# A change to a kernel

A Trainium2 kernel in raw Bass. Each change is traced through the code before it is run; then its result is given, and at the end why.

## The inputs

From the reference program:

~~~python
D_MODEL = 1024
BATCH = 1
SEQ = 256
DEPTH = 2
GRID_W = 64
CTX_LEN = 256
HEAD_DIM = 64
MIX_WIDTH = D_MODEL
A_HEADS = 6
A_KV = 2
A_WINDOW = 128
A_BLOCK = 128
B_HEADS = 4
B_KV = 2
B_BLOCK = 128
C_HEADS = 6
NA_KH = 8
NA_KW = 16
D_FF = 2816
ROPE_THETA = 10000.0
EPS = 1e-6
N_MOD = 9
NEG = -1e30
KV_WIDTHS = (A_KV, A_KV, B_KV, B_KV, C_HEADS, C_HEADS)
W_IN_COLS = MIX_WIDTH + sum(KV_WIDTHS) * HEAD_DIM
DEPTH_2 = 1
RWKV_HEADS = 8
RWKV_HEAD_DIM = 64
RWKV_DIM = RWKV_HEADS * RWKV_HEAD_DIM
RWKV_W_LORA = 64
RWKV_A_LORA = 64
RWKV_G_LORA = 128
RWKV_GN_EPS = 64e-5
MLA_HEADS = 8
MLA_Q_LORA = 256
MLA_KV_LORA = 128
MLA_NOPE_DIM = 64
MLA_ROPE_DIM = 32
MLA_V_DIM = 64
MLA_DIM = MLA_HEADS * MLA_V_DIM
ROPE_BASE = 10000.0
DIFF_HEADS = 4
DIFF_QK_DIM = 64
DIFF_V_DIM = 2 * DIFF_QK_DIM
DIFF_DIM = DIFF_HEADS * DIFF_V_DIM
REL_BUCKETS = 32
REL_MAX_DISTANCE = 128
CONV_WIDTH = 3
N_BRANCHES = 3
Q_BLOCK = 128
NORM_EPS = 1e-6
MLA_COLS = MLA_Q_LORA + MLA_KV_LORA + MLA_ROPE_DIM
def setup_inputs(seed=0):
    out = dict(first_inputs(seed))
    for name, value in second_inputs(seed + 1).items():
        if name != "x":
            out[name + "_2"] = value
    return out
def setup_inputs(seed=0):
    import zlib
    import numpy as np
    out = dict(_drawn_inputs(seed))
    spreads = {}
    factors = {'norm_ffn1': 8.0,
     'norm_mix': 8.0,
     'q_norm_glob': 8.0,
     'k_norm_glob': 8.0,
     'sink_win': 8.0,
     'rpb_nbr': 8.0,
     'norm_ffn2': 8.0,
     'b_gate_2': 2.699,
     'rwkv_w2_2': 38.654,
     'rwkv_a0_2': 5.447,
     'rwkv_k_k_2': 22.506,
     'rwkv_k_a_2': 3.374,
     'rwkv_ln_w_2': 16.006,
     'rwkv_ln_b_2': 36.051,
     'mla_q_norm_2': 8.0,
     'mla_kv_norm_2': 7.249,
     'diff_subln_2': 12.447,
     'ffn_conv_b_2': 13.861,
     'norm_ffn_2': 5.307}
    for name, (base, spread) in spreads.items():
        noise = np.random.default_rng([zlib.crc32(name.encode()), seed]).standard_normal(out[name].shape)
        drawn = base * np.exp(spread * noise) if base else spread * noise
        out[name] = jnp.asarray(drawn.astype(out[name].dtype))
    for name, factor in factors.items():
        out[name] = (out[name] * factor).astype(out[name].dtype)
    return out
~~~

## The kernel

This version passes the check below. Parts that the changes do not touch are left out, as marked.

~~~python
import numpy as np
import concourse.bass as bass
from concourse import mybir
from concourse.alu_op_type import AluOpType as ALU
F32 = mybir.dt.float32
F32R = mybir.dt.float32r
I32 = mybir.dt.int32
ACT = mybir.ActivationFunctionType
AX = mybir.AxisListType
P = 128
D = 1024
KC = D // P
S = 256
T = 2 * S
# ... lines 15 to 22 left out
NBR_ROWS = 4
NBR_COLS = 64
NBR_DR = 2 * NBR_ROWS - 1
# ... lines 26 to 56 left out
def q_columns():
    base = {"win": 0, "glob": 6 * HD, "nbr": 10 * HD}
    cols = []
    for c in range(QCHUNKS):
        for s in range(2):
            g, h, _, _ = head_at(c, s)
            cols += [base[g] + h * HD + d for d in range(HD)]
    return cols
# ... lines 65 to 188 left out
ADA_TILES = 16
ADA_PANELS = 36
# ... lines 191 to 193 left out
def phases():
# ... lines 195 to 206 left out
    for p in out:
        p.offset, p.first, p.first_ada = at, g, j
# ... lines 209 to 213 left out
PHASES, STREAM_SIZE = phases()
PHASE = {p.name: p for p in PHASES}
def panel_array(name, inp):
    def tiles(w, cols=None):
        w = np.asarray(w)
        if cols is not None:
            w = w[:, cols]
# ... lines 221 to 225 left out
    def wide(w, cols, width):
        w = np.asarray(w)[:, cols]
# ... lines 228 to 231 left out
    if kind == "ada":
        w = np.asarray(inp["w_ada"][l])
        rows = w.reshape(KC, P, NMOD, KC, P)[:, :, 0:2].transpose(3, 1, 0, 2, 4).reshape(ADA_FIRST, P, ADA_TILES, P)
        cols = w.reshape(D, ADA_PANELS, 2, P).transpose(1, 3, 2, 0).reshape(ADA_PANELS, P, ADA_TILES, P)
        return np.concatenate([rows, cols[ADA_FIRST:]], 0) if l == 0 else cols
# ... lines 237 to 340 left out
class Engine:
    def __init__(self, nc, queue, name):
        self.q, self.sem, self.n, self.seen = queue, nc.alloc_semaphore(name), 0, {}
    def after(self, *marks):
        for m in marks:
            if m is None:
                continue
            if isinstance(m, list):
                self.after(*m)
                continue
            sem, value = m
            if self.seen.get(sem.name, 0) < value:
                self.q.wait_ge(sem, value)
                self.seen[sem.name] = value
    def do(self, instruction):
        self.n += 1
        instruction.then_inc(self.sem, 1)
        return (self.sem, self.n)
    def last(self):
        return (self.sem, self.n) if self.n else None
class Count:
    def __init__(self, base, step=0, reg=None):
        self.base, self.step, self.reg = base, step, reg
    def plus(self, n):
        v = self.base + n
        return v if self.reg is None else self.reg * self.step + v
    def of(self, table):
        v = table[self.base]
        return v if self.reg is None else self.reg * (table[self.base + self.step] - v) + v
    def static(self):
        return self.reg is None
    def times(self, n):
        return Count(self.base * n, self.step * n, self.reg)
class Stream:
    def __init__(self, nc, e, source, buffers):
# ... lines 376 to 379 left out
        self.s_lo = nc.alloc_semaphore("weights_lo_done")
# ... lines 381 to 384 left out
        self.slot, self.there, self.before = {}, {}, {}
        held, count = [None, None], [0, 0]
        def place(kind, n, slot):
# ... lines 388 to 391 left out
            held[slot] = (self.s_ada if kind == "ada" else self.s_lo, n + 1)
# ... lines 393 to 396 left out
        odd_end = PHASE["rwkv_in"].first
        for ph in PHASES:
            for k in range(ph.n):
                place("own", ph.first + k, 0 if ph.ada and not (k == 1 and k in ph.ada) else (k + (ph.first > odd_end)) % 2)
                if k in ph.ada:
                    place("ada", ph.first_ada + ph.ada_below(k), 1)
    def load(self, kind, n, k, offset, tiles):
        sp, size = self.nc.sync, P * tiles * P
        slot = self.slot[kind][n.base]
        before = self.before[kind][n.base]
        if before is not None:
            values = [b[1] if b else None for b in self.before[kind]]
            sp.wait_ge(before[0], n.of(values))
        at = k.times(size).plus(offset)
        sp.dma_start(self.raw[slot][:, 0:tiles * P], self.source[bass.ds(at, size)].rearrange("(p n) -> p n", p=P))\
            .then_inc(self.s_raw[slot], 16)
    def load_first(self, j, dst):
        size = P * ADA_TILES * P
        self.nc.sync.dma_start(dst, self.source[j * size:(j + 1) * size].rearrange("(p n) -> p n", p=P))\
            .then_inc(self.s_first[j], 16)
    def first_weights(self, j):
        return self.raw[j // 4][:, 512 * (j % 4):512 * (j % 4) + 512]
    def load_first_weights(self, j):
        at = PHASES[0].offset + j * P * 512
        self.nc.sync.dma_start(self.first_weights(j), self.source[at:at + P * 512].rearrange("(p n) -> p n", p=P))\
            .then_inc(self.s_part[j], 16)
    def load_rest(self, second_block):
        def ada_panel(ph, k, step):
            if k.base in ph.ada:
                j = Count(ph.first_ada + ph.ada_below(k.base), step, k.reg)
                self.load("ada", j, j, 0, ADA_TILES)
        before = None
        for ph in PHASES:
            body = UP_BODY if ph.ada and ph.n == FC else 2
            step = ph.ada_below(2 + body) - ph.ada_below(2)
            def panel(k):
                if ph is not PHASES[0] or not k.static() or k.base > 1:
                    self.load("own", Count(ph.first + k.base, k.step, k.reg), k, ph.offset, ph.tiles)
                if k.base > 0:
                    ada_panel(ph, Count(k.base - 1, k.step, k.reg), step)
                elif before is not None:
                    ada_panel(before, Count(before.n - 1), 0)
            lead = min(ph.n, 2 + (body > 2))
            loops = (ph.n - lead) // body if ph.n >= 6 else 0
            while any((k - 1 in ph.ada) != (k - 1 - body in ph.ada) for k in range(lead + body, lead + body * loops)):
                loops -= 1
            for k in range(lead if loops else ph.n):
                panel(Count(k))
            if ph.name == "rwkv_in":
                second_block()
            if loops:
                with self.nc.sync.Fori(0, loops) as i:
                    for k in range(body):
                        panel(Count(lead + k, body, i))
                for k in range(lead + body * loops, ph.n):
                    panel(Count(k))
            before = ph
    def panels_done(self, name):
        return PHASE[name].first + PHASE[name].n
    def split(self, ph, j):
        a, v = self.e.A.q, self.e.V.q
        s = Count(ph.first + j.base, j.step, j.reg)
        raw, to, n = self.raw[self.slot["own"][s.base]], s.base % 2, ph.tiles * P
        a.wait_ge(self.s_raw[self.slot["own"][s.base]], s.of(self.there["own"]))
        if not s.static() or s.base >= 2:
            a.wait_ge(self.s_pe, s.plus(-1))
        a.activation(self.hi[to][:, 0:n], raw[:, 0:n], ACT.Copy).then_inc(self.s_hi, 1)
        v.wait_ge(self.s_hi, s.plus(1))
        v.tensor_tensor(self.lo[to][:, 0:n], raw[:, 0:n], self.hi[to][:, 0:n].bitcast(F32),
                        ALU.subtract).then_inc(self.s_lo, 1)
    def split_piece(self, ph, k, piece):
        a, v = self.e.A, self.e.V
        g = ph.first + k
        slot, to, half = self.slot["own"][g], g % 2, ph.tiles * P // 2
        cols = slice(half * (piece // 2), half * (piece // 2) + half)
        if piece == 0:
            a.q.wait_ge(self.s_raw[slot], self.there["own"][g])
            if g >= 2:
                a.q.wait_ge(self.s_pe, g - 1)
            self.first_half = a.do(a.q.activation(self.hi[to][:, cols], self.raw[slot][:, cols], ACT.Copy))
        elif piece == 2:
            a.q.activation(self.hi[to][:, cols], self.raw[slot][:, cols], ACT.Copy).then_inc(self.s_hi, 1)
        else:
            if piece == 1:
                v.after(self.first_half)
            else:
                v.q.wait_ge(self.s_hi, g + 1)
            r = v.q.tensor_tensor(self.lo[to][:, cols], self.raw[slot][:, cols], self.hi[to][:, cols].bitcast(F32),
                                  ALU.subtract)
            if piece == 3:
                r.then_inc(self.s_lo, 1)
    def quarter(self, ph, i):
        size = ph.tiles * P // 4
        return slice(size * i, size * i + size)
    def split_hi(self, ph, k, i):
        a, g, cols = self.e.A, ph.first + k, self.quarter(ph, i)
        slot, to = self.slot["own"][g], g % 2
        if i == 0:
            a.q.wait_ge(self.s_raw[slot], self.there["own"][g])
            if g > 2:
                a.q.wait_ge(self.s_pe, g - 1)
            self.hi_done = []
        r = a.q.activation(self.hi[to][:, cols], self.raw[slot][:, cols], ACT.Copy)
        if i == 3:
# ... lines 501 to 517 stand in the diff
        k = PHASES.index(ph)
        after = PHASES[k + 1] if k + 1 < len(PHASES) else None
        pe = self.e.T.q
        n_groups = ph.n // ppg
        assert ph.n == n_groups * ppg
        g0 = self.groups
        def group(m):
            par = (g0 + m.base) % 2
            G = Count(g0 + m.base, m.step, m.reg)
            prev = Count(m.base - 1, m.step, m.reg)
            prevG = Count(G.base - 1, m.step, m.reg)
            prev2 = Count(m.base - 2, m.step, m.reg)
            lag2 = second and m.base >= 2
            done = Count(ph.first + m.base * ppg, m.step * ppg, m.reg)
            lag = not m.static() or m.base >= 1
            begun = opened and m.static() and m.base < 2
            def split_next(part):
                nxt = Count(m.base * ppg + part + 1, m.step * ppg, m.reg)
                if nxt.static() and nxt.base == 1 and early:
                    pass
                elif not nxt.static() or nxt.base < ph.n:
                    self.split(ph, nxt)
                elif after is not None:
                    self.split(after, Count(0))
            ends_late = late_last and m.static() and m.base == n_groups - 1
            if split_first and not ends_late:
                split_next(0)
            if lag2:
                second(prev2, par)
            if lag:
                evacuate(prev, 1 - par, prevG, done)
            if lag2:
                third(prev2, par)
            for part in range(0 if begun else ppg):
                if ends_late:
                    for piece in (0, 2, 1):
                        self.split_piece(after, 0, piece)
                elif part or not split_first:
                    split_next(part)
                panel = Count(ph.first + m.base * ppg + part, m.step * ppg, m.reg)
                pe.wait_ge(self.s_lo, panel.plus(1))
                if part == 0 and (not G.static() or G.base >= 2):
                    pe.wait_ge(self.s_ev, G.plus(-1))
                multiply(par, part, panel.base % 2).then_inc(self.s_pe, 1)
                if part == 0 and lag and middle:
                    middle(prev, 1 - par, prevG)
            if lag and finish:
                finish(prev, 1 - par, prevG)
            if m.base == 1 and name in self.rows:
                self.rows[name]()
            for k in range(m.base * ppg, m.base * ppg + ppg):
                if k in ph.ada:
                    self.ada(Count(ph.first_ada + ph.ada_below(k), step, m.reg))
        body = UP_BODY if ph.ada and ppg == 1 else 2
        rounds = (n_groups - 4) // body
        step = ph.ada_below((2 + body) * ppg) - ph.ada_below(2 * ppg)
        if loop and rounds >= 2:
            for m in range(2):
                group(Count(m))
            with self.nc.Fori(0, rounds, engines=[mybir.EngineType.PE, mybir.EngineType.Activation,
                                                  mybir.EngineType.DVE]) as i:
                for u in range(body):
# ... lines 580 to 586 left out
        done = Count(ph.first + ph.n)
# ... lines 588 to 602 left out
def build(nc, ins, out):
# ... lines 604 to 607 left out
    e.V = Engine(nc, nc.vector, "dve_done")
    e.G = Engine(nc, nc.gpsimd, "pool_done")
    pe, act, dve = e.T, e.A, e.V
# ... lines 611 to 664 left out
    st = Stream(nc, e, ins["stream"], (raw, whi, wlo))
# ... lines 666 to 684 left out
    pool = e.G
# ... lines 686 to 752 left out
    def ada_dots(j):
        slot = st.slot["ada"][j.base]
        dve.q.wait_ge(st.s_raw[slot], j.of(st.there["ada"]))
        for c in range(2):
# ... lines 757 to 759 left out
            for s, (rows, product) in enumerate(((c_row[:, :], unread), (c_ctx_psum, w))):
                col = j.times(2).plus(c)
                to = mod[:, s, col:col + 1] if j.static() else mod[:, s, bass.ds(col, 1)]
# ... lines 763 to 774 left out
    st.ada, st.rows = ada_dots, {("up1", 0): rows_first, ("up2", 0): rows_again}
# ... lines 776 to 801 left out
    last_square = [None, None]
    def add_square(c, n, count=None, weighted=None):
        k = count or Count(sq_count[0])
        par = k.base % 2
        if not k.static() or k.base >= 2:
            act.q.wait_ge(s_ss, k.plus(-1))
        src = h[:, c, 0:n]
        r = act.q.activation(prod[par][:, 0:n], src, ACT.Square)
        if weighted is not None:
            r = act.q.activation(prod[par][:, n:2 * n], src, ACT.Square, scale=weighted)
            n = 2 * n
        r.then_inc(s_sq, 1)
        dve.q.wait_ge(s_sq, k.plus(1))
        if not k.static() or k.base >= 1:
            dve.q.wait_ge(s_ss, k.plus(0))
        dve.q.tensor_tensor(ssq[:, 0:n], ssq[:, 0:n], prod[par][:, 0:n], ALU.add).then_inc(s_ss, 1)
        if count is None:
            sq_count[0] += 1
    def last_squares(n, marks, count=None, weighted=None, then=None):
        k = count or Count(sq_count[0])
        tmp = prod[k.base % 2]
        if then and weighted is None:
            st.split_hi(PHASE[then], 1, 0)
        act.q.wait_ge(s_ss, k.plus(-1))
        squared = []
        for part, mark in enumerate(marks):
            src = h[:, KC - 1, part * S:(part + 1) * S]
            act.after(mark)
            if weighted is not None:
                weighted_done = act.do(act.q.activation(tmp[:, S:2 * S], src, ACT.Square, scale=weighted))
            squared.append(act.do(act.q.activation(tmp[:, part * S:(part + 1) * S], src, ACT.Square)))
        if weighted is not None:
            squared.append(weighted_done)
            if then:
                st.split_hi(PHASE[then], 1, 0)
        last_square[:] = tmp, squared
    act.after((s_tok[0], 16))
    dve.after(act.do(act.q.activation(ssq[:, :], h[:, 0, :], ACT.Square)))
    for c in range(1, KC - 1):
        act.after((s_tok[c // 2], 16))
        add_square(c, T)
    last_squares(T, [(s_tok[3], 16)] * 2)
    act.after(loaded)
    dve.after((s_vec, 16))
    pe.after((s_vec, 16), c_ready)
    csil_row = csil[:, :, :].rearrange("p k c -> p (k c)")
    for _ in range(9):
        pe.q.matmul(banks[0][0:32, 0:S], csil[:, 0, :], csil_row, start=True, stop=True)
    split_u = {}
    def norm_scale(n, twice=False, then=None, between=None):
        parts = (1, 0) if twice else range(n // S)
        tmp, squared = last_square
        def sums(x, src, start, stop):
            for t in range(2):
                both = twice and x == 1
                m = pe.q.matmul(banks[4 + x][:, t:t + 1], src[:, x * S + t * P:x * S + (t + 1) * P], cst("ones", 1),
                                start=start and t == 0, stop=stop and t == 1 and not both)
                if both:
                    m = pe.q.matmul(banks[5][:, t:t + 1], src[:, t * P:(t + 1) * P], cst("eps", 1),
                                    start=False, stop=stop and t == 1)
            return m
# ... lines 863 to 870 stand in the diff
            r = act.do(act.q.activation(inv[:, x, :], banks[4 + x][:, 0:2], ACT.Sqrt, scale=1.0 / D,
                                        bias=cst("eps_squared" if x == 1 and twice else "eps", 1)))
            dve.after(r)
            scaled[x] = dve.do(dve.q.reciprocal(inv[:, x, :], inv[:, x, :]))
        marks = [None, None]
        if between:
            between()
        for x in parts:
            pe.after(scaled[x])
            for t in range(2):
                r = pe.q.matmul(banks[4 + x][:, t * P:(t + 1) * P], inv[:, x, t:t + 1].to_broadcast([P, P]), cst("ident"),
                                start=True, stop=True)
            marks[x] = pe.do(r)
        if then:
            st.split_hi(PHASE[then], 1, 1)
        return marks
    scaled = [None, None]
    def clear_squares(n):
        z = dve.do(dve.q.memset(ssq[:, 0:n], 0.0))
        dve.after(z)
    def root_table(function=ACT.Sqrt):
        act.do(act.q.activation(root_warm[:, :], cst("eps", 1), function))
    root_warm = sb("root_warm", [P, 1])
    def norm(streams, coeff, then, twice=False):
# ... lines 895 to 900 stand in the diff
        free = [None, None]
        narrow = 1 if streams == 2 else 2
        to_hi, to_lo = (u_hi, u_lo) if streams == 2 else u_one
        groups = [[(c, s) for s in range(streams)] for c in range(narrow)]
        groups += [[(c, 0), (c, 1)] for c in range(1, KC)] if streams == 2 else [[(c, 0), (c + 1, 0)] for c in range(2, KC, 2)]
        def columns(c, s):
            return (slice(None), c, slice(s * S, s * S + S))
        def by_two(t):
            return t.rearrange("p (a t) -> p a t", a=2)
        def wide(t, g):
            return by_two(t[:, g[0][0], 0:T]) if streams == 2 else t[:, g[0][0]:g[1][0] + 1, 0:S]
        def multiplied(g, par, slim):
            if slim:
                for i, (c, s) in enumerate(g):
                    dve.after(rd[1 if twice else s], free[par])
                    mark = dve.do(dve.q.scalar_tensor_tensor(
                        out=sil[par][:, i * S:i * S + S], in0=h[columns(c, s)], scalar=coeff(c, s)[0],
                        in1=scale_bank[s][:, 0:S], op0=ALU.mult, op1=ALU.mult))
                    yield mark
                return
            factors = by_two(bank_pairs[2][:, :])[:, :, 0:S] if streams == 2 else \
                scale_bank[0][:, 0:S].rearrange("p (o t) -> p o t", o=1).to_broadcast([P, 2, S])
            dve.after(*[x for x in rd if x])
            yield dve.do(dve.q.tensor_tensor(by_two(prod[par][:, :]), wide(h, g), factors, ALU.mult))
        def narrow_hi(g, par, marks):
            done = []
            for i, (c, s) in enumerate(g):
                act.after(marks[i], free[par])
                B = coeff(c, s)[1]
                done.append(act.do(act.q.activation(to_hi[columns(c, s)], sil[par][:, i * S:i * S + S], ACT.Identity,
                                                    bias=B if B is not None else 0.0)))
            return done
        def narrow_lo(g, par, done):
            for i, (c, s) in enumerate(g):
                dve.after(done[i])
                B = coeff(c, s)[1]
                src, high = sil[par][:, i * S:i * S + S], to_hi[columns(c, s)].bitcast(F32)
                ready[c] = dve.do(dve.q.tensor_tensor(to_lo[columns(c, s)], src, high, ALU.subtract) if B is None else
                                  dve.q.scalar_tensor_tensor(out=to_lo[columns(c, s)], in0=src, scalar=B, in1=high,
                                                             op0=ALU.add, op1=ALU.subtract))
        def wide_hi(g, par, marks):
            act.after(marks[0], free[par])
            for i, (c, s) in enumerate(g):
                A, B = coeff(c, s)
                act_done = act.do(act.q.activation(sil[par][:, i * S:i * S + S], prod[par][:, i * S:i * S + S],
                                                   ACT.Identity, scale=A, bias=B if B is not None else 0.0))
            act.after(act_done)
            return [act.do(act.q.activation(wide(to_hi, g), by_two(sil[par][:, :]), ACT.Copy))]
        def wide_lo(g, par, done):
            dve.after(done[0])
            r = dve.do(dve.q.tensor_tensor(wide(to_lo, g), by_two(sil[par][:, :]), wide(to_hi, g).bitcast(F32), ALU.subtract))
            for c, s in g:
                ready[c] = r
        before = None
        for x, g in enumerate(groups):
            par, slim = x % 2, x < narrow or (streams == 2 and x % 3 == 0)
            marks = list(multiplied(g, par, slim))
            done = (narrow_hi if slim else wide_hi)(g, par, marks)
            for c, _ in g:
                high[c] = done if len({c for c, _ in g}) == 1 else [done[-1]]
            if before:
                before[0](*before[1:])
                free[1 - par] = ready[before[1][0][0]]
            before = (narrow_lo if slim else wide_lo, g, par, done)
# ... lines 965 to 974 stand in the diff
    def mod_coeff(l, n):
        return lambda c, s: (mod_a[:, l, n, s, c:c + 1], mod_part(l, 3 * n, s)[:, c:c + 1])
    def three(dst, w, x, start, stop):
        pe.q.matmul(dst, w[0], x[0], start=start, stop=False)
        pe.q.matmul(dst, w[0], x[1], start=False, stop=False)
        return pe.q.matmul(dst, w[1], x[0], start=False, stop=stop)
    def pair_products(par, slot, x, n, ready=None):
        if ready is None:
            for b in range(2):
                for kc in range(KC):
                    r = three(banks[2 * par + b][:, 0:n], tile_of(slot, b * KC + kc), chunk_of(x, kc, 0, n),
                              kc == 0, kc == KC - 1)
            return r
        for kc in range(KC):
            r = high_first([(banks[2 * par + b][:, 0:n], tile_of(slot, b * KC + kc), n) for b in range(2)], x, kc, ready[kc])[1]
        return r
    def high_first(targets, x, kc, ready):
        high, low = ready
        n = max(t[2] for t in targets)
        parts = [(0, n)] if kc or n <= S else [(0, S), (S, n)]
        for part, (lo, hi) in enumerate(parts):
            pe.after(high[part] if len(parts) > 1 else high)
            for dst, w, width in targets:
                if lo < width:
                    end = min(hi, width)
                    moving = x[0][:, kc, lo:end]
                    pe.q.matmul(dst[:, lo:end], w[0], moving, start=kc == 0 and part == 0, stop=False)
                    pe.q.matmul(dst[:, lo:end], w[1], moving, start=False, stop=False)
        pe.after(low)
        return [pe.q.matmul(dst, w[0], x[1][:, kc, 0:width], start=False, stop=kc == KC - 1) for dst, w, width in targets]
    def tile_of(slot, t, width=P):
        return (whi[slot][:, t * P:t * P + width], wlo[slot][:, t * P:t * P + width])
    def chunk_of(pair, c, lo, hi):
        return (pair[0][:, c, lo:hi], pair[1][:, c, lo:hi])
    u = (u_hi, u_lo)
    s_sil = nc.alloc_semaphore("gate_activated")
    s_hh = nc.alloc_semaphore("hidden_hi_done")
    s_hl = nc.alloc_semaphore("hidden_lo_done")
    hidden_count = [0]
    far = Arena()
    hidden = [far.new(f"hidden_{n}", [P, FC, T], F32R) for n in ("hi", "lo")]
    far.at = 4 * APART
    hidden_s = [far.new(f"hidden_x_{n}", [P, FC, S], F32R) for n in ("hi", "lo")]
    def at(m):
        return m.plus(0)
    def finish_hidden(n, dst, sq0):
        def finish(m, par, G):
            k = Count(sq0 + m.base, m.step, m.reg)
            act.q.wait_ge(st.s_ev, G.plus(1))
            act.q.activation(dst[0][:, at(m), 0:n], prod[par][:, 0:n], ACT.Copy).then_inc(s_hh, 1)
            dve.q.wait_ge(s_hh, k.plus(1))
            dve.q.tensor_tensor(dst[1][:, at(m), 0:n], prod[par][:, 0:n],
                                dst[0][:, at(m), 0:n].bitcast(F32), ALU.subtract).then_inc(s_hl, 1)
        return finish
    def gate_up(name, n, ready, x, hidden):
        h0 = hidden_count[0]
        first = [ready] if ready else []
        def multiply(par, part, slot):
            return pair_products(par, slot, x, n, first.pop() if first else None)
        def evacuate(m, par, G, done):
            k = Count(h0 + m.base, m.step, m.reg)
            act.q.wait_ge(st.s_pe, at(done))
            if not G.static() or G.base >= 2:
                act.q.wait_ge(st.s_ev, G.plus(-1))
            act.q.activation(sil[par][:, 0:n], banks[2 * par][:, 0:n], ACT.Silu).then_inc(s_sil, 1)
            dve.q.wait_ge(s_sil, k.plus(1))
            if not k.static() or k.base >= 2:
# ... lines 1042 to 1044 left out
        st.run(name, multiply, evacuate, finish_hidden(n, hidden, h0), early=True, ahead=True, opened=not ready)
        hidden_count[0] += FC
    def down(name, n, gates, hidden, then, weight=None):
# ... lines 1048 to 1057 left out
        def evacuate(m, par, G, done):
# ... lines 1059 to 1061 left out
            if m.static() and m.base == KC - 1:
                marks = residual_parts(at(m), banks[2 * par], n, lambda s: gates(m, s), G)
                last_squares(n, marks, k, weighted, then)
                return
            residual(at(m), banks[2 * par], n, lambda s: gates(m, s)).then_inc(st.s_ev, 1)
        def square(m, par, G):
            k = Count(q0 + m.base, m.step, m.reg)
            weighted = vec[:, bass.ds(m.plus(VC.at[weight]), 1)] if weight else None
            if m.static() and m.base == KC - 2:
                root_table()
            act.q.wait_ge(st.s_ev, G.plus(1))
            add_square(at(m), n, count=k, weighted=weighted)
        st.run(name, multiply, evacuate, ppg=2, early=True, middle=square)
# ... lines 1075 to 1081 left out
    def residual_parts(m, bank, n, gate, G):
        marks = []
        for s in range(n // S):
# ... lines 1085 to 1087 left out
            if hi == n and G is not None:
                r.then_inc(st.s_ev, 1)
                marks.append((st.s_ev, G.plus(1)))
# ... lines 1091 to 1093 left out
    def mod_gate(l, n):
        def gate(m, s):
            if m.static():
# ... lines 1097 to 1110 left out
    def bias_map():
        s_pos = nc.alloc_semaphore("positions_loaded")
        pool.after(loaded, pool.last())
        pool.q.dma_start(prow[:, :], ins["pos_row"]).then_inc(s_pos, 16)
        pool.q.dma_start(pcol[:, :], ins["pos_col"]).then_inc(s_pos, 16)
        pool.after((s_pos, 32), (s_vec2, 16), (st.s_pe, PHASE[("out", L1 - 1)].first + 2))
# ... lines 1117 to 1143 left out
    def opening():
# ... lines 1145 to 1160 left out
        def weights_lo(j):
# ... lines 1162 to 1164 left out
            if j % 4 == 3:
                r.then_inc(st.s_lo, 1)
                weights[j] = (st.s_lo, j // 4 + 1)
# ... lines 1168 to 1171 left out
        def chunk_hi(j):
# ... lines 1173 to 1177 left out
            for s in range(2):
                A, B = coeff(j, s)
# ... lines 1180 to 1203 left out
        def products(panel, j):
# ... lines 1205 to 1207 left out
            for s in range(2 if by_stream else 1):
                pe.after(high[s] if by_stream else high)
                cols = slice(s * S, s * S + S) if by_stream else slice(0, T)
                for b in range(2):
                    for w in (first_hi, first_lo):
                        pe.q.matmul(banks[2 * panel + b][:, cols], w[:, panel, j, b * P:b * P + P], u_hi[:, j, cols],
                                    start=j == 0 and s == 0 and w is first_hi, stop=False)
# ... lines 1215 to 1232 left out
        chunk_hi(1)
        weights_lo(1)
        columns_begin(2)
        chunk_lo(1)
        columns_end(2)
        weights_hi(2)
        for k in range(1, KC):
            if k == 3:
                root_table(ACT.Silu)
            if k + 1 < KC:
                chunk_hi(k + 1)
                weights_lo(k + 1)
                chunk_lo(k + 1)
            if k + 2 < KC:
                weights_hi(k + 2)
            products(0, k)
            if k + 2 < KC:
                columns_begin(k + 2)
            products(1, k - 1)
            if k + 2 < KC:
                columns_end(k + 2)
            if k in (5, 6):
                for quarter in (2 * k - 10, 2 * k - 9):
                    st.split_hi(PHASES[0], 2, quarter)
            if k in (6, 7):
                for quarter in (2 * k - 12, 2 * k - 11):
                    st.split_lo(PHASES[0], 2, quarter)
        clear_squares(T)
        products(1, KC - 1)
    opening()
    for l in range(L1):
        last = l == L1 - 1
        ready = norm(2, mod_coeff(l, 0), ("up1", l)) if l else None
        gate_up(("up1", l), T, ready, u, hidden)
        if l == 0:
            mod_gates(0, 0)
            mod_scales(0, 1)
            mod_gates(0, 1)
        else:
            mod_gates(1, 1)
            mod_scales(1, 2)
            mod_gates(1, 2)
        down(("down1", l), T, mod_gate(l, 0), hidden, ("in", l))
        if l == 0:
            mod_scales(0, 2)
        ready = norm(2, mod_coeff(l, 1), ("in", l))
        qn = S if last else T
        streams_q = qn // S
        ar = Arena()
        q_at = ARENA_AT + ar.at
        qT = ar.new(f"qT{l}", [P, QCHUNKS, qn])
        k_at = ARENA_AT + ar.at
        kT = ar.new(f"kT{l}", [P, KCHUNKS, T])
        vt = ar.new(f"v{l}", [P, 4, 5 * P])
        tab = ar.new(f"tables{l}", [P, CC.at["causal"] - CC.kept])
        nbr = ar.new(f"nbr_bias{l}", [P, 6, NBR_DR + 1, NBR_COLS])
        pbuf = [ar.new(f"probs{l}_{i}", [P, 2, T]) for i in range(N_PROBS)]
        ptb = [ar.new(f"probs_t{l}_{i}", [P, 2, 4, S]) for i in range(2)]
        y_hi = nc.alloc_sbuf_tensor_at(f"y_hi{l}", [P, QCHUNKS, qn], F32R, offset=q_at)
        y_in_k = nc.alloc_sbuf_tensor_at(f"y_lo_k{l}", [P, KCHUNKS, T], F32R, offset=k_at)
        y_own = ar.new(f"y_lo{l}", [P, 3, qn], F32R)
        assert ar.at <= arena_size - (MAP_BYTES if last else 0)
# ... lines 1295 to 1306 stand in the diff
        n_nbr = 0
        for half in range(2):
            for hh in range(6):
                o = (l * 6 + hh) * NBR_DR * SKEW + NBR_COLS - 1
                src = skew[o:o + NBR_COLS * pitch].rearrange("(c n) -> c n", n=pitch)[:, 0:NBR_DR * SKEW]
                src = src.rearrange("c (r j) -> c r j", j=SKEW)[:, :, 0:NBR_COLS]
                dst = nbr[64 * half:64 * half + 64, hh, half:half + NBR_DR, :]
                pool.q.dma_start(dst, src).then_inc(s_nbr, 16)
                n_nbr += 16
        nbr_loaded = (s_nbr, n_nbr)
        if last:
            pool.q.wait_ge(st.s_ada, L1 * ADA_PANELS)
            pool.q.dma_start(vec_2[:, :], ins["vec_2"]).then_inc(s_vec2, 16)
            map_ready = bias_map()
        neg_sink = sb(f"neg_sink{l}", [P, 6])
        stat = sb(f"stat{l}", [P, 3, 4, 2])
        rms = sb(f"rms{l}", [P, 24])
        half_cols = cst("half_ones").rearrange("p (a b) -> p a b", b=64)[:, :, 0]
        squares = {("q", 3): prod[0], ("q", 4): prod[1], ("k", 1): sil[0]}
# ... lines 1326 to 1332 stand in the diff
        def next_bank():
            j = jobs_done[0] % 2
            if not inside_tile[0]:
                jobs_done[0] += 1
            pe.after(bank_free[j])
            return j, banks[6 + j]
        inside_tile, small = [False], []
        def small_job():
            inside_tile[0] = True
            yield from small.pop(0)
            inside_tile[0] = False
        def q_cols(kind):
            return qn if kind == "q" else T
        pieces = []
        def split_next():
            if pieces:
                st.split_piece(*pieces.pop(0))
        def split_begin(ph, k, order=(0, 1, 2, 3)):
            pieces.extend((ph, k, x) for x in order)
        def in_tile(i):
            kind, c = IN_TILES[i]
            n, g = q_cols(kind), in_first + i // 2
            j, bank = next_bank()
            if i % 2 == 0:
                pe.q.wait_ge(st.s_lo, g + 1)
            step = 2 if n == T else 4
            for kc in range(KC):
                r = three(bank[:, 0:n], tile_of(g % 2, (i % 2) * KC + kc), chunk_of(u, kc, 0, n), kc == 0, kc == KC - 1)
                if kc == KC - 1 and i % 2 == 1:
                    r.then_inc(st.s_pe, 1)
                elif kc == KC - 1:
                    half_done = pe.do(r)
                if kc == 1:
                    flush()
                    if i % 2 == 0:
                        split_begin(*((PHASE[("in", l)], i // 2 + 1) if i + 2 < len(IN_TILES) else (PHASE[("out", l)], 0)))
                if kc == KC // 2 - 1 and small:
                    yield from small_job()
                elif kc == KC - 2:
                    flush()
                if kc % step == step - 1:
                    split_next()
                    if n != T and i % 2 == 0:
                        split_next()
                    yield step * (0.69 if n == T else 0.36)
            waiting.append(tile_out(kind, c, n, j, bank, (st.s_pe, g + 1) if i % 2 else half_done))
        def first_tiles():
            n = [q_cols(kind) for kind, _ in IN_TILES[0:2]]
            places = [next_bank() for _ in n]
            pe.q.wait_ge(st.s_lo, in_first + 1)
            for kc in range(KC):
                first, second = high_first([(places[b][1][:, 0:n[b]], tile_of(in_first % 2, b * KC + kc), n[b])
                                            for b in range(2)], u, kc, ready[kc])
            half_done = pe.do(first)
            second.then_inc(st.s_pe, 1)
            yield KC * 0.69 * (n[0] + n[1]) / T
            for i, done in enumerate((half_done, (st.s_pe, in_first + 1))):
                waiting.append(tile_out(*IN_TILES[i], n[i], *places[i], done))
            flush()
        def tile_out(kind, c, n, j, bank, done):
            def evacuate():
                act.after(done)
                if kind == "v":
                    r = act.do(act.q.activation(v_feat[:, :], bank[:, :], ACT.Copy))
                elif (kind, c) in squares:
# ... lines 1398 to 1400 left out
                elif kind == "q":
# ... lines 1402 to 1484 left out
        def out_tile(i):
            half, m = i // 8, i % 8
            g = out_first + i // 4
            j, bank = next_bank()
            if i % 4 == 0:
                pe.q.wait_ge(st.s_lo, g + 1)
            step = 2 if qn == T else 4
            for k in range(4):
# ... lines 1493 to 1497 left out
                elif k == 3:
                    tile_done = pe.do(r)
                if k == step - 1:
                    flush()
                    if i % 4 == 0:
                        split_begin(*((PHASE[("out", l)], i // 4 + 1) if i < 12 else (PHASE[("up2", l)], 0)),
# ... lines 1504 to 1511 left out
            def evacuate():
                dve.after(done)
                gate = lambda s: mod_g[:, l, 1, s, m:m + 1]
                if half and m == KC - 1:
                    square_pending()
                    last_squares(qn, residual_parts(m, bank, qn, gate, None), then=("up2", l))
# ... lines 1518 to 1533 left out
        def program():
# ... lines 1535 to 1538 left out
            for i in range(2, len(IN_TILES)):
# ... lines 1540 to 1549 left out
                elif i == 8:
# ... lines 1551 to 1561 left out
        def fill(us):
            ahead[0] += us
            while ahead[0] > 0 and not all_heads_left[0]:
                cost = next(work)
                if cost is None:
# ... lines 1567 to 1588 left out
        def exponentials(i):
# ... lines 1590 to 1599 left out
            if stream == 0 and kind == "nbr":
                dve.after(prepared["nbr"])
                first = NBR_DR - NBR_ROWS - 2 * qt
                h0_ = 2 * (c - 5)
                bias = nbr[:, h0_:h0_ + 2, first:first + NBR_ROWS, :].rearrange("p h r c -> p h (r c)")
                left = b[:, :, 0:S]
            if bias is not None:
# ... lines 1607 to 1707 left out
        if l == 0:
            pool.q.wait_ge(st.s_pe, PHASE[("out", l)].first + PHASE[("out", l)].n)
            pool.q.dma_start(c_ctx_row[:, :], ins["c_rows"][:, 1, :]).then_inc(s_rows, 16)
        streams = 1 if last else 2
        ready = norm(streams, mod_coeff(l, 2), ("up2", l))
        hid = hidden_s if last else hidden
        gate_up(("up2", l), streams * S, ready, u if streams == 2 else u_one, hid)
# ... lines 1715 to 1718 left out
        if last:
            both_gains = sb("both_gains", [P, KC])
            dve.do(dve.q.tensor_tensor(both_gains[:, :], vcol("norm_final", 0, KC), vcol("norm_mix_2", 0, KC), ALU.mult))
        down(("down2", l), streams * S, mod_gate(l, 2), hid, "rwkv_in" if last else ("up1", 1), "norm_final" if last else None)
# ... lines 1723 to 1731 left out
    hidden_free = (st.s_pe, PHASE[("down2", L1 - 1)].first + 16)
    ready = norm(1, lambda c, s: (both_gains[:, c:c + 1], None), "rwkv_in", twice=True)
# ... lines 1734 to 1748 left out
    first = []
    def pair_multiply(par, part, slot):
        return pair_products(par, slot, u_one, S, first.pop() if first else None)
# ... lines 1752 to 1804 left out
    def side_quarter(n, q):
        name, k = side_list[n]
        g = PHASE[name].first + k
        slot, b = g % 2, q // 2
        if q == 0:
            pe.q.wait_ge(st.s_lo, g + 1)
# ... lines 1811 to 1823 left out
    def side_evac(n):
        name, k = side_list[n]
        act.q.wait_ge(st.s_pe, PHASE[name].first + k + 1)
# ... lines 1827 to 1851 left out
        elif name == "mla_in" and k == 0:
            for b in range(2):
                r = act.q.activation(cq[:, b, :], side_target(n, b), ACT.Copy)
        elif name == "mla_in":
# ... lines 1856 to 1864 left out
    def side_panels():
        for n in range(len(side_list)):
            for q in range(4):
# ... lines 1868 to 1871 left out
                if n < 16:
                    if q == 0 and n > 0:
                        st.split(PHASE[name], Count(k))
                else:
                    for piece in ((0,), (1, 2), (3,), ())[q]:
                        st.split_piece(PHASE[name], k, piece)
# ... lines 1878 to 1981 left out
    def token_sums(src, mark, bank, cols):
        pe.after(mark)
        w = int(cols.shape[1])
        for c in range(4):
            for t in range(2):
                o = (2 * c + t) * w
                z = pe.q.matmul(bank[:, o:o + w], src[:, c, t * P:(t + 1) * P], cols, start=True, stop=True)
# ... lines 1989 to 2132 left out
    for n in range(1, 6):
# ... lines 2134 to 2148 left out
        for t_, first_bank in ((Tm, 2), (TT, 4))[final:]:
            for j in range(2):
                cols = slice(512 * j, 512 * j + 512)
                level_added = dve.do(dve.q.tensor_tensor(flat4(t_[:, :, :])[:, cols], flat4(t_[:, :, :])[:, cols],
# ... lines 2153 to 2156 left out
        elif n == 2:
            angles_ready = next(turn_angles)
        elif n == 3:
            act.after(angles_ready)
            trig_done = [act.do(act.q.activation(cos_t, cos_t, ACT.Sin)), act.do(act.q.activation(sin_t, ang, ACT.Sin))]
        elif n == 4:
# ... lines 2163 to 2279 left out
    def group_norm():
# ... lines 2281 to 2285 left out
        for i in range(2):
            cols = slice(512 * i, 512 * i + 512)
            cen = dve.do(dve.q.scalar_tensor_tensor(out=yf[:, cols], in0=banks[i][:, :], scalar=-1.0 / HD,
                                                    in1=yf[:, cols], op0=ALU.mult, op1=ALU.add))
# ... lines 2290 to 2529 left out
    for i in range(len(diff_units)):
# ... lines 2531 to 2533 left out
        if builder is None:
            if next(epilogue, "over") == "over":
                builder = mla_inputs()
        if builder is not None:
# ... lines 2538 to 2543 left out
    for i in range(len(mla_units) + 3):
# ... lines 2545 to 2548 left out
        if tail is None and next(builder, "over") == "over" and i >= 3:
            gates_free.update({c: mla_ready["all"] for c in range(12, 17)})
            tail = diff_norm()
        if tail is not None:
# ... lines 2553 to 2555 left out
    assert tail is not None and next(tail, None) is None and "diff" in rwkv_out
# ... lines 2557 to 2570 left out
    def branch_evac(m, par, G, done):
# ... lines 2572 to 2577 left out
        if not m.static() or m.base >= 2:
# ... lines 2579 to 2589 left out
    first.append([([(s_hh, hidden_count[0] + c + 1)], (s_hl, hidden_count[0] + c + 1)) for c in range(KC)])
    hidden_count[0] += KC
    def wo_evac(m, par, G, done):
# ... lines 2593 to 2599 left out
        if m.base == KC // 2 - 1:
            last_squares(S, [(st.s_ev, G.plus(1))], then="up_2")
        else:
            act.q.wait_ge(st.s_ev, G.plus(1))
# ... lines 2604 to 2606 left out
    over = [pe.last(), act.last(), (st.s_pe, st.panels_done("w_o"))]
# ... lines 2608 to 2617 left out
    first.append(ready)
    def vdyn(name, m, b):
        o = VC.at[name] + b * FC + m.base
        o -= VC.kept
        return vec_2[:, o:o + 1] if m.static() else vec_2[:, bass.ds(m.reg * m.step + o, 1)]
    def up_evac(m, par, G, done):
        act.q.wait_ge(st.s_pe, at(done))
        if not m.static() or m.base >= 2:
# ... lines 2626 to 2633 left out
        dve.q.wait_ge(st.s_ev, G.plus(1))
# ... lines 2635 to 2641 left out
    def up_product(m, par):
# ... lines 2643 to 2646 left out
        if not m.static() or m.base >= 2:
# ... lines 2648 to 2668 left out
    def down2_evac(m, par, G, done):
# ... lines 2670 to 2672 left out
        if m.static() and m.base == KC - 1:
            last_squares(S, [(st.s_ev, G.plus(1))], k)
            return
    def down2_square(m, par, G):
        if m.static() and m.base == KC - 2:
            root_table()
        act.q.wait_ge(st.s_ev, G.plus(1))
# ... lines 2680 to 2702 left out
~~~

## The check

Each version is built for the chip and then run in the instruction-level simulator with its race detector on. The run must end, and the outputs must be finite and agree with the reference within bounds. A version can fail by a data race, a semaphore race, a deadlock, NaN or inf, wrong values, a read of memory that it has not written, or a refusal by the build. The simulator fills memory that was never written with NaN and refuses most reads of bytes that still belong to an earlier tile.

## Change 1, to the kernel above

~~~diff
--- before.py
+++ after.py
@@ -501,17 +501,21 @@
             r.then_inc(self.s_hi, 1)
         else:
             self.hi_done.append(a.do(r))
-    def split_lo(self, ph, k, i):
-        v, g, cols = self.e.V, ph.first + k, self.quarter(ph, i)
+    def split_lo(self, ph, k, i, v=None):
+        v, g, cols = v or self.e.V, ph.first + k, self.quarter(ph, i)
         slot, to = self.slot["own"][g], g % 2
         if i == 3:
             v.q.wait_ge(self.s_hi, g + 1)
         else:
             v.after(self.hi_done[i])
+        if v is self.e.G:
+            v.after(v.last())
         r = v.q.tensor_tensor(self.lo[to][:, cols], self.raw[slot][:, cols], self.hi[to][:, cols].bitcast(F32),
                               ALU.subtract)
         if i == 3:
             r.then_inc(self.s_lo, 1)
+        elif v is self.e.G:
+            v.do(r)
     def run(self, name, multiply, evacuate, finish=None, ppg=1, loop=True, second=None, third=None, early=False, ahead=False, middle=None,
             split_first=False, late_last=False, opened=False):
         ph = PHASE[name]
@@ -863,8 +867,9 @@
         pe.after((s_ss, sq_count[0]), loaded)
         for x in parts:
             sums(x, ssq, True, False)
+        low_engine = pool if len(parts) == 2 and not twice else dve
         if then:
-            st.split_lo(PHASE[then], 1, 0)
+            st.split_lo(PHASE[then], 1, 0, low_engine)
         for x in parts:
             pe.after(*(squared if x == 1 and twice else [squared[x]]))
             act.after(pe.do(sums(x, tmp, False, True)))
@@ -895,6 +900,7 @@
         rd = norm_scale(streams * S, twice, then)
         scale_bank = [banks[5 if twice else 4], banks[5]]
         ph = PHASE[then] if then else None
+        low_engine = pool if streams == 2 else dve
         dve.after(mods_ready[0])
         act.after(mods_ready[0])
         ready, high = [None] * KC, [None] * KC
@@ -965,10 +971,10 @@
             if ph and x in hi_at[streams]:
                 st.split_hi(ph, 1, hi_at[streams][x])
             if ph and x in lo_at[streams]:
-                st.split_lo(ph, 1, lo_at[streams][x])
+                st.split_lo(ph, 1, lo_at[streams][x], low_engine)
         before[0](*before[1:])
         if ph:
-            st.split_lo(ph, 1, 3)
+            st.split_lo(ph, 1, 3, low_engine)
         clear_squares(2 * S if twice else streams * S)
         return list(zip(high, ready))
     hi_at, lo_at = {2: {3: 2, 5: 3}, 1: {2: 2, 3: 3}}, {2: {3: 1, 6: 2}, 1: {3: 1, 4: 2}}
@@ -1295,12 +1301,14 @@
         y_lo = {5: y_in_k[:, 2, 0:qn], 6: y_in_k[:, 3, 0:qn], 7: y_in_k[:, 4, 0:qn], 4: y_in_k[:, 1, 0:qn],
                 2: y_in_k[:, 0, 0:qn], 3: y_own[:, 0, :], 0: y_own[:, 1, :], 1: y_own[:, 2, :]}
         tables[0], tables[1] = tab, CC.kept
+        in_first, out_first = PHASE[("in", l)].first, PHASE[("out", l)].first
         pool.q.wait_ge(st.s_pe, PHASE[("down1", l)].first + 16)
         s_tab = nc.alloc_semaphore(f"tables_loaded{l}")
         pool.q.dma_start(tab[:, :], ins["const"][:, CC.kept:CC.at["causal"]]).then_inc(s_tab, 16)
         tab_ready = (s_tab, 16)
         s_nbr = nc.alloc_semaphore(f"nbr_bias_loaded{l}")
         pool.q.wait_ge(*rpb_in_dram)
+        pool.after((st.s_lo, in_first + 2))
         z = [pool.do(pool.q.memset(nbr[0:64, :, NBR_DR, :], 0.0)),
              pool.do(pool.q.memset(nbr[64:128, :, 0, :], 0.0))]
         pitch = rows * SKEW - 1
@@ -1326,7 +1334,6 @@
         spread = sil[1]
         v_feat, rope_tmp = diag, prod[0][:, 0:S]
         at_tile = {x: i for i, x in enumerate(IN_TILES)}
-        in_first, out_first = PHASE[("in", l)].first, PHASE[("out", l)].first
         sink_ready = dve.do(dve.q.tensor_scalar(neg_sink[:, :], vcol(("sink", l), 0, 6), -1.0, None, ALU.mult))
         evacuated, prepared, bank_free = {}, {}, [None, None]
         jobs_done = [0]
~~~

### Trace

**Step 1. The hunks in order.**
- `split_lo` takes an optional engine. On `self.e.G` each piece first waits for that engine's last mark. Pieces 0 to 2 gain an increment of `pool_done`, and piece 3 keeps `r.then_inc(self.s_lo, 1)`. Buffers: `lo[to]`, `raw[slot]`, `hi[to]`; semaphores `s_hi`, `s_lo`.
- `norm_scale`: piece 0 goes to `pool` when `len(parts) == 2 and not twice`.
- `norm`: `low_engine = pool if streams == 2 else dve`.
- `norm`: pieces 1, 2 and 3 go to that engine.
- Layer body: `in_first, out_first` move up, and the Pool queue gains `pool.after((st.s_lo, in_first + 2))` before the `nbr` memsets.
- The old `in_first, out_first` line is removed.

**Step 2. Do both functions choose the same engine?** With streams 2 and `twice` False, `range(512 // 256)` has length 2, so both choose Pool. With streams 1, `range(1)` has length 1, so both choose DVE. In the `twice` call `parts` is `(1, 0)`, but `not twice` gives DVE, and streams is 1. The choices agree. Pool is used for `("in",0)`, `("in",1)`, `("up1",1)` and `("up2",0)`. For `("up2",1)` streams is 1, so DVE remains. The direct call in `opening` passes no engine and stays on DVE. `pool = e.G` is set before `norm_scale` is defined, so the name and the `is` test hold.

**Step 3. Operands on Pool.** All three operands lie in SBUF: `raw`, `hi` and `lo` are stream buffers, and `sp.dma_start(self.raw[slot]...` confirms it for raw. No PSUM operand appears, so the GpSimd prohibition is not met. The subtraction has two fp32 inputs of 512 columns (16 tiles × 128 / 4) and is elementwise in place of partition. Slow, but legal as far as the printed lines show.

**Step 4. Data order of the Pool pieces.** Does Pool read `hi` before ACT wrote it? Pieces 0 to 2 use `v.after(self.hi_done[i])`, marks of the ACT queue; piece 3 uses `v.q.wait_ge(self.s_hi, g + 1)`. Could it overwrite `lo[to]` while PE reads panel g-2? ACT waits `s_pe, g - 1` before quarter 0, and Pool follows ACT's mark, so PE has finished panel g-2. Does `s_lo` at piece 3 cover pieces 0 to 2? The Trainium skill's GPSIMD page warns that consecutive Pool instructions are no barrier between the Q7 cores; here `v.after(v.last())` waits for piece 2, which itself waited for piece 1. All four pieces are covered.

**Step 5. Can Pool block for ever?** For `("in", l)` the pieces are emitted in `norm`, before the wait on `down1` and before the new wait. The new wait `s_lo >= in_first + 2` asks for the increment that piece 3, earlier on the same queue, makes. For `("up2",0)` the preceding printed Pool wait is for the end of `out`, which precedes the norm anyway. No cycle is visible.

**Step 6. Who now increments `s_lo`, and in what order?** Before the change the printed increments came from one queue, DVE: `split`, `split_piece`, `split_lo`, `weights_lo`. A value therefore named a panel. With F = `ph.first`, panel F is still raised by DVE to F+1, panel F+1 by Pool to F+2, and panel F+2 by DVE to F+3. Two orders are needed.

First order, F before F+1: Pool's piece 3 waits for ACT's hi quarter 3. In `norm`, ACT emits it after `act.after(marks[...])` on DVE marks later than the panel F split. That side closes.

**Step 7. Second order, F+1 on Pool before F+2 on DVE, in the `in` phase.** `place` gives alternate slots if the phase has no `ada`: panel 0 slot 0, panel 1 slot 1, panel 2 slot 0. The load of panel 2 then waits for slot 0's previous holder, `(s_lo, n + 1)` = in_first+1, which is only panel 0. `split_piece(ph, 2, 0)` makes ACT wait `s_pe >= g - 1` = in_first+1, met by `second.then_inc(st.s_pe, 1)` in `first_tiles`. That tile waited `s_lo >= in_first + 1` only. DVE's piece 3 then waits `s_hi >= in_first + 3`, which is ACT's work. Nothing in this chain contains Pool's piece 3.

So DVE's increment for panel 2 may arrive while Pool still computes panel 1. `s_lo` would reach in_first+2 from it, and `in_tile(2)` with `pe.q.wait_ge(st.s_lo, g + 1)` = in_first+2 would start on an unfinished `wlo[1]`. The new Pool wait can be met by the same wrong increment.

**Step 8. Could another path order them?** In emission, the splits of panel 2 lie inside `in_tile(2)`, after its PE wait. But PE's wait does not hold ACT or DVE. A DVE instruction waiting for a PE product made after that wait would close it; the bodies of `tile_out` and the small jobs are left out, so such a path is not shown. The added `pool.after` holds Pool, never DVE.

**Step 9. The same question in `run`, for `("up2",0)` and `("up1",1)`.** In group 0, `nxt.base == 1 and early` skips panel 1. In group 1, `split_next(0)` splits panel 2 before the evacuation of group 0: ACT waits `s_pe >= F+1`, then DVE waits `s_hi >= F+3` and raises `s_lo`. PE needs only panel F for that.

The raw slot matters. If the phase has `ada` panels and 1 is not among them, panels 1 and 2 both take slot 0, and the load of panel 2 waits for `s_lo >= F+2`, which does order Pool first. If 1 is in `ph.ada`, panel 1 takes slot 1 and panel 2's load waits for F+1 only, leaving the pair open. With no `ada`, slots alternate and it is open as well. The list of `ada` sets is left out, so this site is conditional. Later panels come from DVE alone and raise no new question.

**Step 10. Sync waits.** `load` waits on `(s_lo, n + 1)` to refill a raw slot. For panel 1's slot the value F+2 can likewise be supplied by DVE's panel 2, permitting a refill under Pool's read. This follows from the same lost order.

**Step 11. Weighing.** Data edges within the pieces hold, no deadlock is visible and operands are legal. In ordinary timing Pool's four 512-column pieces would finish while PE works through panel F, so values would likely be right. What is lost is the single-queue order of `s_lo`: two engines count on one semaphore, and the printed lines carry no edge from Pool's increment to DVE's next one in the `in` phase. The `wait_ge(s_lo, in_first + 2)` can be met by either increment. The unseen evacuation code could supply an edge, so some chance of passing remains. The forecast is a semaphore race on `s_lo`, ahead of the data race on `wlo` or `raw` that would follow from it.

Verdict before the run: it fails with a semaphore race (chance of passing: 32 in 100).

### Result

The version failed with a semaphore race.

~~~text
SemaphoreRace: DVE (I-2490) increments semaphore 113:weights_lo_done from 40 to 41 and is not ordered after SP (I-18789)'s wait for it >= 40, which can be met by Pool (I-2344) (incremented it to 40) and also by this update: on hardware the wait may pass after either.
~~~

## Trying a fix

Steps 7 and 10 found it. With `in_first` likely 38, Pool's panel 1 raises `weights_lo_done` to 40, DVE's panel 2 to 41, and SP's refill waits for 40. DVE must wait for Pool's mark before its next increment, also in `split`, for the site in step 9.

~~~diff
--- before.py
+++ after.py
@@ -384,4 +384,5 @@
         self.groups = 0
         self.slot, self.there, self.before = {}, {}, {}
+        self.pool_low = None
         held, count = [None, None], [0, 0]
         def place(kind, n, slot):
@@ -462,4 +463,5 @@
             a.wait_ge(self.s_pe, s.plus(-1))
         a.activation(self.hi[to][:, 0:n], raw[:, 0:n], ACT.Copy).then_inc(self.s_hi, 1)
+        self.e.V.after(self.pool_low)
         v.wait_ge(self.s_hi, s.plus(1))
         v.tensor_tensor(self.lo[to][:, 0:n], raw[:, 0:n], self.hi[to][:, 0:n].bitcast(F32),
@@ -481,4 +483,5 @@
                 v.after(self.first_half)
             else:
+                v.after(self.pool_low)
                 v.q.wait_ge(self.s_hi, g + 1)
             r = v.q.tensor_tensor(self.lo[to][:, cols], self.raw[slot][:, cols], self.hi[to][:, cols].bitcast(F32),
@@ -515,4 +518,6 @@
         if i == 3:
             r.then_inc(self.s_lo, 1)
+            if v is self.e.G:
+                self.pool_low = (self.s_lo, g + 1)
         elif v is self.e.G:
             v.do(r)
~~~

DVE's first increment after each Pool panel now follows a wait that only Pool's increment can complete, so it is ordered after everything the SP wait counted. Pool's piece 3 depends on work emitted in `norm`, so no cycle is visible. The `seen` table emits each wait once, in the static groups before any loop. A left-out Pool wait or a second race hidden by this one is the remaining risk; passing is likely. Chance of passing: 82 in 100.

The patched version passed the check.

The pass confirms that the reported order was the missing edge and that holding DVE ends in no deadlock. The patch cures it and gives up DVE's freedom to finish panel 2 before Pool's panel 1. The forecast's "in the static groups" fits `split` only: in the `in` phases `split_piece` emits the wait, outside `group`. The hunk in `split` was not tested alone, and the patched version was not run on a chip.

## Why change 1 failed

A wait for at least a count is safe from an increment that it did not count if that increment is ordered after the wait, or after the increments that it counted. This rule of semaphore waits decides the case. Before the change DVE's one in-order queue supplied the second order: it made the splits of panels 0, 1 and 2 in turn.

On hardware the results could be wrong: SP could refill `raw` under Pool's read, and PE could read an unfinished `wlo`. The Trainium skill's architecture overview says that engines run in parallel and synchronize only through semaphores.

The trace in hindsight. Step 7 decided it, and step 10 named the kind of wait that the checker reported.

Step 9 has a false detail: "splits panel 2 before the evacuation of group 0". `gate_up` calls `st.run` without `split_first`, so `evacuate` is emitted first and `split_next` follows. That evacuation needs only panel F, so the finding stands.

Step 6 counts `weights_lo` as DVE's, but its engine is in left-out lines. Step 8's doubt is settled for the reported pair: the run found no edge there. Step 9's sites were not reported, and no run shows whether they needed the wait that the patched version adds in `split`. The data races that steps 7 and 10 foresee lose their way in, since DVE now waits for Pool's increment.

To carry over. When one of several increments of a counting semaphore moves to another engine, look for what now orders the next increment on the old engine, because the single queue that ordered them is gone. It is safe if it comes after the moved increment, or after every wait that counts the moved increment and not the next one.
